# A change to a kernel

A Trainium2 kernel in Tile. Each change is traced through the code before it is run; then its result is given, and at the end why.

## The inputs

From the reference program:

~~~python
D_MODEL = 1024
BATCH = 1
SEQ = 512
DEPTH = 2
CTX_LEN = 256
GRID_W = 64
A_WIDTH = 512
A_GROUPS = 4
CHUNK = 128
B_HEADS = 8
B_QK_DIM = 64
B_V_DIM = 2 * B_QK_DIM
B_WIDTH = B_HEADS * B_V_DIM
QK_COLS = 2 * B_HEADS * B_QK_DIM
Q_BLOCK = 128
ROPE_THETA = 10000.0
C_WIDTH = 512
CONV_W = 3
N_BRANCH = 3
D_FF = 2816
EPS = 1e-6
A_U = 0
A_V = A_U + A_WIDTH
B_Q = A_V + A_WIDTH
B_K = B_Q + QK_COLS
B_V = B_K + QK_COLS
C_IN = B_V + B_WIDTH
GATE = C_IN + 3 * C_WIDTH
IN_COLS = GATE + N_BRANCH * D_MODEL
kernel_name = 'hybrid_sgu_diffattn_shortconv_dit'
_drawn_inputs = setup_inputs
def setup_inputs(seed: int = 0) -> dict:
    key = jax.random.key(seed)
    ks = jax.random.split(key, 32)
    D = D_MODEL
    def nrm(k, shape, scale):
        return jax.random.normal(k, shape, jnp.float32) * scale
    return {
        'x': nrm(ks[0], (BATCH, SEQ, D), 1.0),
        'c': nrm(ks[1], (BATCH, D), 1.0),
        'ctx': nrm(ks[2], (BATCH, CTX_LEN, D), 1.0),
        'c_ctx': nrm(ks[3], (D,), 1.0),
        'ada_w': nrm(ks[4], (DEPTH, D, 6 * D), 0.5 * D ** -0.5),
        'ada_b': nrm(ks[5], (DEPTH, 6 * D), 0.02),
        'norm1_g': 1.0 + nrm(ks[6], (DEPTH, D), 0.02),
        'norm2_g': 1.0 + nrm(ks[7], (DEPTH, D), 0.02),
        'w_in': nrm(ks[8], (DEPTH, D, IN_COLS), D ** -0.5),
        'sgu_ln_g': 1.0 + nrm(ks[9], (DEPTH, A_WIDTH), 0.02),
        'sgu_w': nrm(ks[10], (DEPTH, A_GROUPS, CHUNK, CHUNK), CHUNK ** -0.5),
        'sgu_b': 1.0 + nrm(ks[11], (DEPTH, A_GROUPS, CHUNK), 0.02),
        'q_norm_g': 1.0 + nrm(ks[12], (DEPTH, B_QK_DIM), 0.02),
        'k_norm_g': 1.0 + nrm(ks[13], (DEPTH, B_QK_DIM), 0.02),
        'lam_q1': nrm(ks[14], (DEPTH, B_QK_DIM), 0.1),
        'lam_k1': nrm(ks[15], (DEPTH, B_QK_DIM), 0.1),
        'lam_q2': nrm(ks[16], (DEPTH, B_QK_DIM), 0.1),
        'lam_k2': nrm(ks[17], (DEPTH, B_QK_DIM), 0.1),
        'subln_g': 1.0 + nrm(ks[18], (DEPTH, B_V_DIM), 0.02),
        'conv_w': nrm(ks[19], (DEPTH, CONV_W, C_WIDTH), CONV_W ** -0.5),
        'w_br_a': nrm(ks[20], (DEPTH, A_WIDTH, D), A_WIDTH ** -0.5),
        'w_br_b': nrm(ks[21], (DEPTH, B_WIDTH, D), B_WIDTH ** -0.5),
        'w_br_c': nrm(ks[22], (DEPTH, C_WIDTH, D), C_WIDTH ** -0.5),
        'w_out': nrm(ks[23], (DEPTH, D, D), D ** -0.5),
        'ffn_up': nrm(ks[24], (DEPTH, D, 2 * D_FF), D ** -0.5),
        'ffn_conv_w': nrm(ks[25], (DEPTH, CONV_W, 2 * D_FF), CONV_W ** -0.5),
        'ffn_conv_b': nrm(ks[26], (DEPTH, 2 * D_FF), 0.02),
        'ffn_down': nrm(ks[27], (DEPTH, D_FF, D), D_FF ** -0.5),
    }
def setup_inputs(seed=0):
    import zlib
    import numpy as np
    out = dict(_drawn_inputs(seed))
    spreads = {}
    factors = {'norm1_g': 4.613,
     'norm2_g': 17.838,
     'sgu_ln_g': 50.845,
     'sgu_b': 50.054,
     'q_norm_g': 32.15,
     'k_norm_g': 27.687,
     'lam_q1': 3.558,
     'lam_k1': 11.266,
     'lam_q2': 3.613,
     'lam_k2': 4.852,
     'subln_g': 200.0,
     'ffn_conv_b': 21.031}
    for name, (base, spread) in spreads.items():
        noise = np.random.default_rng([zlib.crc32(name.encode()), seed]).standard_normal(out[name].shape)
        drawn = base * np.exp(spread * noise) if base else spread * noise
        out[name] = __import__('jax').numpy.asarray(drawn.astype(out[name].dtype))
    for name, factor in factors.items():
        out[name] = (out[name] * factor).astype(out[name].dtype)
    return out
~~~

## The kernel

This version passes the check below. Parts that the changes do not touch are left out, as marked.

~~~python
import math
from contextlib import ExitStack
from itertools import islice
import numpy as np
import concourse.bass as bass
import concourse.tile as tile
from concourse import mybir
from concourse.masks import make_identity
F32 = mybir.dt.float32
F32R = mybir.dt.float32r
I32 = mybir.dt.int32
AF = mybir.ActivationFunctionType
ALU = mybir.AluOpType
AX = mybir.AxisListType
PSUM = bass.MemoryType.PSUM
DRAM = bass.MemoryType.DRAM
NL, NC, T, D = 512, 256, 768, 1024
NH, QD, VD = 8, 64, 128
FF = 2816
NFT = FF // 128
EPS = 1e-6
GROUPS = [(0, 8), (8, 16), (16, 22)]
C_U, C_VS, C_Q, C_K, C_V, C_C, C_G = 0, 512, 1024, 2048, 3072, 4096, 5632
PC_ADAB, PC_N1, PC_N2, PC_CW, PC_FW, PC_FB, PC_SUB, PC_LNG = 0, 48, 56, 64, 76, 208, 252, 253
PC_N = 257
RW_QG, RW_KG, RW_QS, RW_KS, RW_LAM, RW_N = 0, 64, 128, 192, 256, 512
N_HALF = 2 * (NH * 3 + 12 + 4 + 4 + 24 + 8 + 8 + 8 + 44 + 24)
N_ADA = 4 * 24
N_LAST = 3
N_VS = 2
def weave(*gens, tick=lambda: None):
    act = [[g, 0.0, float(tot)] for g, tot in gens]
    while act:
        act.sort(key=lambda e: e[1] / e[2])
        e = act[0]
        try:
            e[1] += next(e[0])
        except StopIteration:
            act.remove(e)
        tick()
class Stream:
    def __init__(self, nc, dram, pool, rbufs, sbufs):
        self.nc, self.dram, self.pool = nc, dram, pool
        self.rbufs, self.sbufs = rbufs, sbufs
        self.lo_eng, self.late = nc.vector, False
        self.keys, self.loaded, self.split, self.done, self.want = [], 0, 0, 0, 0
        self.raw, self.hl, self.pend = {}, {}, []
    def load_to(self, n):
        self.want = max(self.want, min(n, N_HALF))
        while self.loaded < min(self.want, self.done + self.rbufs):
            i = self.loaded
            t = self.pool.tile([128, 1024], F32, tag="wraw", bufs=self.rbufs, name="wraw")
            self.nc.sync.dma_start(t, self.dram[i])
            self.raw[i] = t
            self.loaded += 1
    def low(self, upto=N_HALF):
        while self.pend and self.pend[0][0] <= upto:
            i, raw, hi, lo = self.pend.pop(0)
            self.lo_eng.tensor_tensor(lo, raw, hi.bitcast(F32), ALU.subtract)
            self.done += 1
        self.load_to(0)
    def split_to(self, n):
        n = min(n, N_HALF)
        while self.split < n:
# ... lines 65 to 69 left out
            hi = self.pool.tile([128, 1024], F32R, tag="whi", bufs=self.sbufs, name="whi")
            lo = self.pool.tile([128, 1024], F32R, tag="wlo", bufs=self.sbufs, name="wlo")
            self.nc.scalar.copy(hi, raw)
            self.pend.append((i, raw, hi, lo))
            self.hl[i] = (hi, lo)
# ... lines 75 to 77 left out
    def take(self, *key, ahead=1):
        i = len(self.keys)
        self.keys.append(key)
        self.split_to(i + 1 + ahead)
        self.low(i)
        self.load_to(i + 1 + ahead + self.rbufs)
        return self.hl.pop(i)
    def ahead(self):
        i = len(self.keys) + 2
        self.split_to(i)
        self.load_to(i + self.rbufs)
class Raw:
    def __init__(self, nc, dram, pool, bufs):
        self.nc, self.dram, self.pool, self.bufs, self.limit = nc, dram, pool, bufs, 0
        self.keys, self.loaded, self.raw = [], 0, {}
    def load_to(self, n):
        while self.loaded < min(n, self.limit):
            i = self.loaded
            t = self.pool.tile([128, 1024], F32, tag="araw", bufs=self.bufs, name="araw")
            self.eng.dma_start(t, self.dram[i])
            self.raw[i] = t
            self.loaded += 1
    def start(self, pool, chunks, bufs, eng):
        self.eng = eng
        self.pool, self.bufs = pool, bufs
        self.limit = len(self.keys) + 4 * chunks
        self.load_to(len(self.keys) + min(bufs, 2))
    def take(self, *key):
        i = len(self.keys)
        self.keys.append(key)
        self.load_to(i + 1)
        return self.raw.pop(i)
class Net:
    def __init__(self, tc, d, out):
        self.tc, self.nc, self.d, self.out = tc, tc.nc, d, out
        self.later, self.pre, self.cp, self.defer = [], {}, {}, None
        self.bg = iter(())
        self.np = 0
        self.sq_eng = self.nc.vector
    def rsqrt(self, pool, v, n, tag):
        y = pool.tile([128, n], F32, tag=tag + "y", bufs=1, name="rsy")
        t = pool.tile([128, n], F32, tag=tag + "t", bufs=1, name="rst")
        nv = pool.tile([128, n], F32, tag=tag + "n", bufs=1, name="rsn")
        self.rsqrt_in(y, v, t, nv)
        return y
    def rsqrt_in(self, y, v, t, nv):
        for _ in self.rsqrt_ops(y, v, t, nv):
            pass
    def rsqrt_ops(self, y, v, t, nv):
        nc = self.nc
# ... lines 128 to 132 left out
        for _ in range(3):
# ... lines 134 to 139 left out
    def tick(self, n):
        for _ in islice(self.bg, n):
            pass
    def split(self, hi, lo, x):
        self.nc.scalar.copy(hi, x)
        self.nc.vector.tensor_tensor(lo, x, hi.bitcast(F32), ALU.subtract)
    def gemm(self, w, ks, xs, segs, pss, c0=0, first=True, last=True):
# ... lines 147 to 159 left out
    def fm(self, key, ks=None, xs=None, segs=None, w=None, c0=0, ahead=True):
        segs = segs or self.segs
        w = w or self.ws.take(*key)
        pss = [self.mm.tile([128, 512], F32, tag="mm", name="mm") for _ in segs]
        self.gemm(w, ks or list(range(8)), xs or self.h, segs, pss, c0)
        if ahead:
            self.ws.ahead()
            self.flush()
        return pss
    def flush(self):
        todo, self.later = self.later, []
        for f in todo:
            f()
    def ada_fin(self, cols, l, n):
        for s, c in enumerate(cols):
            self.nc.vector.tensor_tensor(self.mod[l][s][:, 4 * n:4 * n + 4], c,
                                         self.pc[l][:, PC_ADAB + 4 * n:PC_ADAB + 4 * n + 4], ALU.add)
    def ada_pe(self, l, n):
        nc = self.nc
        ps = self.ad.tile([128, 512], F32, tag="ad", name="ad")
# ... lines 180 to 188 left out
        rows = self.small.tile([2, 512], F32, tag="adarow", bufs=1, name="adarow")
        nc.scalar.copy(rows, ps[0:2, :])
        yield 1000
        def fin():
            pt = self.ad.tile([128, 512], F32, tag="ad", name="ad")
            for i in range(4):
                nc.tensor.transpose(pt[:, 2 * i:2 * i + 2], rows[:, i * 128:(i + 1) * 128], self.ident[0:2, 0:2])
            pv = pt[:, 0:8].rearrange("p (i s) -> p s i", s=2)
            self.ada_fin([pv[:, s, :] for s in range(2)], l, n)
        yield fin
    def ada_dve(self, l, n):
        nc = self.nc
        ns = 2 if l == 0 or n < 4 else 1
        acc = [self.ast.pool.tile([128, 512], F32, tag=f"aacc{s}", bufs=2, name="aacc") for s in range(ns)]
# ... lines 203 to 215 left out
        def fin():
            pt = self.ad.tile([128, 512], F32, tag="ad", name="ad")
            for s in range(ns):
                for i in range(4):
                    nc.tensor.matmul(pt[:, 4 * s + i:4 * s + i + 1], lhsT=acc[s][:, i * 128:(i + 1) * 128],
                                     rhs=self.ones[:, 0:1], start=True, stop=True)
            self.ada_fin([pt[:, 4 * s:4 * s + 4] for s in range(ns)], l, n)
        yield fin
    def ada_rows(self, pool):
        self.srow = pool.tile([128, 1024, 2], F32, tag="srow", bufs=1, name="srow")
        self.nc.gpsimd.dma_start(self.srow.rearrange("p k s -> p (k s)"), self.sscr[0:1, :].to_broadcast([128, 2048]))
        self.junk = lambda: pool.tile([128, 512], F32, tag="junk", bufs=1, name="junk")
    def ada_t(self, l, n):
        nc = self.nc
        ns = 2 if l == 0 or n < 4 else 1
        acc = self.small.tile([128, 3, 4], F32, tag="aacc", bufs=2, name="aacc")
# ... lines 232 to 259 left out
    def scales(self, l, which):
        ns = 2 if l == 0 or which == 0 else 1
        b0 = 24 * which
        return [(self.small.tile([128, 8], F32, tag=f"A{s}", bufs=2, name="acol"), self.mod[l][s][:, b0:b0 + 8])
                for s in range(ns)]
    def scales_set(self, sc, l, which, c0=0, c1=8):
        g = (PC_N1, PC_N2)[which]
        for s, (a, _) in enumerate(sc):
            self.nc.vector.scalar_tensor_tensor(a[:, c0:c1], self.mod[l][s][:, 24 * which + 8 + c0:24 * which + 8 + c1],
                                                1.0, self.pc[l][:, g + c0:g + c1], ALU.add, ALU.mult)
    def sq_acc(self, pool, k, x, o, m):
        nc = self.nc
        if k == 0:
            if o == 0:
                self.acc = pool.tile([128, T], F32, tag="nacc", bufs=1, name="nacc")
            nc.scalar.activation(self.acc[:, o:o + m], x, AF.Square)
        else:
            if self.defer is None:
                s = pool.tile([128, T], F32, tag="nsq", bufs=2, name="nsq")[:, :m]
            else:
                s = pool.tile([128, 256], F32, tag="nsb", bufs=2, name="nsb")[:, :m]
            nc.scalar.activation(s, x, AF.Square)
            add = lambda: self.sq_eng.tensor_tensor(self.acc[:, o:o + m], self.acc[:, o:o + m], s, ALU.add)
            if self.defer is None:
                add()
            else:
                self.defer.append(add)
    def norm_stat(self, o, m, bg=False):
        nc = self.nc
        nb = m // 128
        ps = self.ad.tile([128, 512], F32, tag="ad", name="st")
# ... lines 291 to 293 left out
        v = self.small.tile([128, nb], F32, tag=f"nv{nb}", bufs=2, name="nv")
        nc.vector.tensor_scalar(v, ps[:, 0:nb], 1.0 / D, EPS, ALU.mult, ALU.add)
        if not bg:
            return self.rsqrt(self.small, v, nb, f"n{nb}")
        y, t, nv = (self.small.tile([128, nb], F32, tag=f"n{nb}{c}", bufs=1, name="rs") for c in "ytn")
        self.bg = self.rsqrt_ops(y, v, t, nv)
        return y
    def norm_rows(self, dst, r, m):
        nc = self.nc
        ps = self.ad.tile([128, 512], F32, tag="ad", name="st")
        for b in range(m // 128):
            nc.tensor.matmul(ps[:, b * 128:(b + 1) * 128], lhsT=r[:, b:b + 1].to_broadcast([128, 128]),
                             rhs=self.ident, start=True, stop=True)
        nc.scalar.copy(dst, ps[:, :m])
    def norm_h(self):
        self.h = []
        for k in range(8):
            hh = self.slots.tile([128, T], F32R, tag=f"H{2 * k}", name="hh")
            hl = self.slots.tile([128, T], F32R, tag=f"H{2 * k + 1}", name="hl")
            self.h.append((hh, hl))
    def norm_apply(self, tmp, sc, xs, rb, seg, cut=8, pre=False):
        nc = self.nc
        o, m, s = seg
        a, b = sc[s]
        def scaled(k):
            t = tmp()[:, :m]
            nc.vector.scalar_tensor_tensor(t, xs[k], a[:, k:k + 1], rb, ALU.mult, ALU.mult)
            return t
# ... lines 322 to 334 left out
    def halves(self, pkeys, segs, evac):
        ws, pss = [], []
        def step(k, part, which=None):
            o = part[0]
            for i, key in enumerate(pkeys):
# ... lines 340 to 345 left out
                if j not in pss[i]:
                    pss[i][j] = self.mm.tile([128, 512], F32, tag="mm", name="mm")
                ps = pss[i][j] if j else pss[i][0][:, o:]
                self.gemm(ws[i], [k], self.h, [part], [ps], first=(k == 0), last=(k == 7))
        def finish(part, k0):
            n = len(pkeys)
            for i, key in enumerate(pkeys):
                for k in range(k0 if type(k0) is int else k0[i], 8):
                    step(k, part, i)
                evac(key, [pss[i][j] for j in sorted(pss[i])])
                if i < n - 1:
                    self.ws.split_to(len(self.ws.keys) + i + 1)
                    self.ws.load_to(len(self.ws.keys) + i + 1 + self.ws.rbufs)
        return step, finish
    def startup(self, xp, xt, load_x, pkeys, evac):
        nc = self.nc
        pa, pb = self.parts()
        self.ast.start(xp, 2, 7, nc.sync)
        for n in (1, 1, 2, 1, 2, 1):
            for _ in range(n):
# ... lines 366 to 368 left out
        rb = xp.tile([128, T], F32, tag="rb", bufs=1, name="rb")
        ada = self.ada_chunks(self.ada_pe, [(0, 2), (0, 0)])
        g3, g1 = (self.ada_chunks(f, [(0, n)]) for f, n in ((self.ada_dve, 3), (self.ada_pe, 1)))
        def two(*gs):
            for g in gs:
                next(g)
                next(g)
        k = 0
        for i in range(16):
# ... lines 378 to 398 left out
        tmp = lambda: xp.tile([128, T], F32, tag="nsq", bufs=2, name="nt")
# ... lines 400 to 402 left out
        for _ in ada:
# ... lines 404 to 430 left out
        for _ in g1:
# ... lines 432 to 447 left out
    def parts(self):
        return [(0, 512, 0), (512, 256, 1)] if len(self.segs) == 2 else [(0, 256, 0), (256, 256, 0)]
    def boundary(self, pool, l, which, xt, pkeys, segs, evac, tail, xb=None, tmpb=None):
        parts = self.parts()
        (ao, am, _), (bo, bm, _) = parts
# ... lines 453 to 455 left out
        tmp = lambda: pool.tile([128, T], F32, tag="nsq", bufs=2, name="nt")
        rb = pool.tile([128, T], F32, tag="rb", bufs=1, name="rb")
# ... lines 458 to 464 left out
        for i, w in enumerate(ws):
            ps = self.mm.tile([128, 512], F32, tag="mm", name="mm")
            self.gemm(w, ks, xs, [parts[0]], [ps])
            resid(m0 + i, parts[0], ps)
        for i, w in enumerate(ws):
            ps = self.mm.tile([128, 512], F32, tag="mm", name="mm")
# ... lines 471 to 488 left out
        for k in range(8):
# ... lines 490 to 502 left out
            if k < 7:
                next(ga)
            for f in self.defer:
                f()
# ... lines 507 to 522 left out
        if both:
            for k in range(8):
                next(gb)
                for i, lag in enumerate((0, 2, 4)):
                    if k >= lag:
# ... lines 528 to 531 left out
    def attn_load(self, l):
        nc = self.nc
        rl = self.slots.tile([128, T], F32, tag="A7", name="rl")
        nc.gpsimd.dma_start(rl[:, 0:RW_N], self.d["rows"][l:l + 1, :].to_broadcast([128, RW_N]))
        cs = self.slots.tile([128, T], F32, tag="B0", name="cs")[:, 0:512].rearrange("p (i b c) -> p i b c", i=2, b=4)
        nc.gpsimd.dma_start(cs, self.d["rope"])
        return rl, cs
    def attn_setup(self, l, pool, rl, cs):
        nc = self.nc
        row = rl[:, 0:RW_N]
        self.cosg = pool.tile([128, 2, 8, 64], F32, tag="cosg", name="cosg")
        self.sing = pool.tile([128, 2, 8, 64], F32, tag="sing", name="sing")
        self.gqk = pool.tile([128, 2, 64], F32, tag="gqk", name="gqk")
# ... lines 545 to 553 left out
    def attn_lam(self, l, pool, rl):
        nc = self.nc
        row = rl[:, 0:RW_N]
        lt = rl[:, 512:640].rearrange("p (i c) -> p i c", i=2)
        lam = row[:, RW_LAM:RW_LAM + 256].rearrange("p (i s c) -> p i s c", i=2, s=2)
        nc.vector.tensor_tensor(lt, lam[:, :, 0, :], lam[:, :, 1, :], ALU.mult)
        ls = pool.tile([128, 2], F32, tag="ls", name="ls")
        nc.vector.tensor_reduce(ls, lt, AX.X, ALU.add)
        nc.scalar.activation(ls, ls, AF.Exp)
        self.neglam = self.small.tile([128, 1], F32, tag="neglam", bufs=2, name="neglam")
        lam_init = 0.8 - 0.6 * math.exp(-0.3 * l)
        nc.vector.tensor_scalar(self.neglam, ls[:, 1:2], ls[:, 0:1], -lam_init, ALU.subtract, ALU.add)
    def qk_proj(self, l, h, pool, st):
# ... lines 567 to 569 left out
        zs = pool.tile([128, 2, 6, 128], F32, tag="zs", bufs=1, name="zs")
        ss = pool.tile([128, 3, 8], F32, tag="ss", bufs=1, name="ss")
        def stats(c):
            q0 = 0 if l == 0 or c < 2 else 1
            sq = pool.tile([128, 2, 256], F32, tag="rt", bufs=2, name="sq")
            nc.scalar.activation(sq[:, q0:], zs[:, q0:, 2 * c:2 * c + 2, :].rearrange("p q b c -> p q (b c)"), AF.Square)
            nc.vector.tensor_reduce(ss[:, c, 4 * q0:], sq[:, q0:].rearrange("p q (s c) -> p (q s) c", c=64), AX.X, ALU.add)
        for b in range(6 if l == 0 else 4):
            ps = self.mm.tile([128, 512], F32, tag="mm", name="mm")
# ... lines 579 to 588 left out
            if b == 5:
                self.ws.ahead()
            nc.scalar.copy(zs[:, :, b, :], ps[:, :256].rearrange("p (q c) -> p q c", q=2))
            if b % 2:
                stats(b // 2)
            yield 1300
        if l == 1:
            ps = self.mm.tile([128, 512], F32, tag="mm", name="mm")
# ... lines 597 to 606 left out
            kc = pool.tile([128, 2, 4, 64], F32, tag="ry", bufs=2, name="kc").rearrange("p q s c -> p (q s c)")[:, :256]
            nc.scalar.copy(kc, ps[:, :256])
            def kc_tr():
                pt = self.mm.tile([128, 512], F32, tag="mm", name="mmT")
                for b in range(2):
                    nc.tensor.transpose(pt[:, b * 128:(b + 1) * 128], kc[:, b * 128:(b + 1) * 128], self.ident)
                nc.scalar.copy(zs[:, 1, 4:6, :], pt[:, :256].rearrange("p (b c) -> p b c", b=2))
                stats(2)
            st["kc"] = kc_tr
            yield 1300
        st["zs"], st["ss"] = zs, ss
    def qk_norm(self, l, h, pool, st):
        nc = self.nc
        ssf = st["ss"].rearrange("p c s -> p (c s)")
        if l == 1:
            nc.vector.memset(ssf[:, 16:20], 1.0)
        nc.vector.tensor_scalar(ssf, ssf, 1.0 / QD, EPS, ALU.mult, ALU.add)
        st["r"] = self.rsqrt(pool, ssf, 24, "qk")
    def qk_rope(self, l, c, pool, st):
# ... lines 626 to 631 left out
        yt = pool.tile([128, 2, 4, 64], F32, tag="ry", bufs=2, name="ry")
        y = yt[:, q0:]
        if c < 2:
            t2 = pool.tile([128, 2, 4, 64], F32, tag="rt", bufs=2, name="rt")
            cg, sg = self.cosg[:, :, 4 * c:4 * c + 4, :], self.sing[:, :, 4 * c:4 * c + 4, :]
            nc.vector.tensor_tensor(t2[:, :, :, 0:32], zn[:, :, :, 32:64], sg[:, :, :, 0:32], ALU.mult)
            nc.vector.tensor_tensor(t2[:, :, :, 32:64], zn[:, :, :, 0:32], sg[:, :, :, 32:64], ALU.mult)
            nc.vector.tensor_tensor(y, zn, cg, ALU.mult)
            nc.vector.tensor_tensor(y, y, t2, ALU.add)
        else:
            nc.vector.tensor_tensor(y, zn, self.gqk[:, q0:].unsqueeze(2).to_broadcast([128, nq, 4, 64]), ALU.mult)
        return yt, q0
    def qk_hl(self, yt, q0, pool):
        nc = self.nc
        qs = None
        if q0 == 0:
            qs = pool.tile([128, 4, 128], F32R, tag="qs", bufs=2, name="qs")
            nc.scalar.copy(qs[:, :, 0:64], yt[:, 0])
            nc.vector.tensor_tensor(qs[:, :, 64:128], yt[:, 0], qs[:, :, 0:64].bitcast(F32), ALU.subtract)
        ks = pool.tile([128, 4, 128], F32R, tag="ks", bufs=2, name="ks")
        nc.scalar.copy(ks[:, :, 0:64], yt[:, 1])
        nc.vector.tensor_tensor(ks[:, :, 64:128], yt[:, 1], ks[:, :, 0:64].bitcast(F32), ALU.subtract)
        return qs, ks
    def qk_tr(self, l, h, pool, st):
        nc = self.nc
        qT = pool.tile([128, 2, 2, T], F32R, tag="qT", bufs=1, name="qT")
        kT = [self.slots.tile([128, T], F32R, tag=f"B{1 + a}", name="kT") for a in range(2)]
        y = self.qk_rope(l, 2, pool, st)
        yield 1500
        for c in range(3):
            qs, ks = st.pop(("rope", c))
            t0 = c * 256
            for v, src in enumerate((qs, ks)):
                if src is None:
                    continue
                pt = self.mm.tile([128, 512], F32R, tag="mm", name="mmT")
# ... lines 668 to 671 left out
                if v == 0:
                    nc.scalar.copy(qT[:, 0, :, t0:t0 + 256], pf.rearrange("p (a t) -> p a t", a=2))
                    for i, j in ((0, 64), (64, 0)):
                        nc.sync.dma_start(qT[i:i + 64, 1, :, t0:t0 + 256].bitcast(F32),
                                          qT[j:j + 64, 0, :, t0:t0 + 256].bitcast(F32))
                else:
                    for a in range(2):
                        nc.scalar.copy(kT[a][:, t0:t0 + 256], pf[:, 256 * a:256 * a + 256])
            if c == 0:
                st["rope", 2] = self.qk_hl(*y, pool)
            yield 1700
        st["q"], st["k"] = qT, kT
    def v_proj(self, l, h, pool, st):
        nc = self.nc
        w = self.ws.take("v", l, h)
        zv = self.slots.tile([128, T], F32, tag="B0", name="zv")
        for o, m, _ in ((0, 512, 0), (512, 256, 1)):
            ps = self.mm.tile([128, 512], F32, tag="mm", name="mm")
# ... lines 690 to 693 left out
            if o:
                self.ws.ahead()
            nc.scalar.copy(zv[:, o:o + m], ps[:, :m])
            yield 2.6 * m
        st["zv"] = zv
    def v_tr(self, l, h, pool, st):
        nc = self.nc
        zv = st["zv"]
        vh = pool.tile([128, 6, 128], F32R, tag="vh", bufs=1, name="vh")
        vl = pool.tile([128, 6, 128], F32R, tag="vl", bufs=1, name="vl")
        st["vh"], st["vl"] = vh, vl
        for b0, nb in ((0, 4), (4, 2)):
            pt = self.mm.tile([128, 512], F32, tag="mm", name="mmT")
            for b in range(nb):
                nc.tensor.transpose(pt[:, b * 128:(b + 1) * 128], zv[:, (b0 + b) * 128:(b0 + b + 1) * 128], self.ident)
            pv = pt[:, :nb * 128].rearrange("p (b e) -> p b e", b=nb)
            nc.scalar.copy(vh[:, b0:b0 + nb, :], pv)
            nc.vector.tensor_tensor(vl[:, b0:b0 + nb, :], pv, vh[:, b0:b0 + nb, :].bitcast(F32), ALU.subtract)
            yield 430
    def c_first(self, key, pss, segs):
        _, l, b, i = key
        nc = self.nc
        if b == 1:
            self.cp[i] = self.slots.tile([128, T], F32, tag=("A4", "A5")[i], name="cp")
        for (o, m, _), ps in zip(segs, pss):
            p = self.cp[i][:, o:o + m]
            if b == 1:
                nc.scalar.copy(p, ps[:, :m])
            else:
                nc.vector.tensor_tensor(p, p, ps[:, :m], ALU.mult)
    def c_fill(self, l, pool, scr):
        nc = self.nc
        segs = self.segs
        n = sum(s[1] for s in segs)
        pc = self.pc[l]
        def half(b, i, evac, kind="c", mid=None):
            w = self.ws.take(kind, l, b, i) if kind == "c" else self.ws.take(kind, l, i)
            for o, m, _ in segs:
                ps = self.mm.tile([128, 512], F32, tag="mm", name="mm")
                for q in range(4):
                    self.gemm(w, [2 * q, 2 * q + 1], self.h, ((o, m, 0),), (ps,), first=(q == 0), last=(q == 3))
                    if mid and q == 2:
                        mid((o, m, 0))
                    if q == 3:
                        if o == segs[-1][0]:
                            self.ws.ahead()
                        evac(o, m, ps)
                    yield 2.6 * m
        def mul(dst):
            def f(o, m, ps):
                nc.vector.tensor_tensor(dst[:, o:o + m], dst[:, o:o + m], ps[:, :m], ALU.mult)
            return f
        ps = self.cp
        def first(i):
            ps[i] = self.slots.tile([128, T], F32, tag="B7", name="cp")
            return half(1, i, lambda o, m, q: nc.scalar.copy(ps[i][:, o:o + m], q[:, :m]))
        for i in range(4):
            if i > 1:
                yield first(i)
            if i:
                yield half(2, i, mul(ps[i]))
            c = pool().tile([128, T], F32, tag="cc", bufs=1, name="cc")
            def conv(seg):
                self.conv(c, ps[i], [pc[:, PC_CW + 4 * j + i:PC_CW + 4 * j + i + 1] for j in range(3)], None, [seg])
            yield half(0, i, mul(c), mid=conv)
            nc.sync.dma_start(scr[i][:, :n], c[:, :n])
        self.vg = []
        for i in range(N_VS):
            v = self.slots.tile([128, T], F32, tag=("B0", "B7")[i], name="vg")
            self.vg.append(v)
            yield half(0, i, lambda o, m, q: nc.scalar.copy(v[:, o:o + m], q[:, :m]), "vs")
    def scores(self, pool, st, t0, k0, nk):
        nc = self.nc
        mn = self.small.tile([128, 2], F32, tag="mn", bufs=2, name="mn")
        col = t0 // 128 * 8 + st["h"]
        sm = self.sm0[:, col:col + 1], self.small.tile([128, 1], F32, tag="sm", bufs=2, name="sm")
        p, ss = [], []
        for a in range(2):
            if a == 0 or nk > 512:
                s = self.sp.tile([128, 1024], F32, tag="S", name="S")
            c0 = a * nk if nk <= 512 else 0
            for v in range(2):
                for o in range(0, nk, 512):
                    m = min(512, nk - o)
                    nc.tensor.matmul(s[:, c0 + o:c0 + o + m], lhsT=st["q"][:, v, a, t0:t0 + 128],
                                     rhs=st["k"][a][:, k0 + o:k0 + o + m], start=(v == 0), stop=(v == 1))
            ss.append(s[:, c0:c0 + nk])
        if nk <= 256:
            nc.vector.tensor_reduce(mn, s[:, :2 * nk].rearrange("p (a k) -> p a k", a=2), AX.X, ALU.min)
        for a in range(2):
            if nk > 256:
                nc.vector.tensor_reduce(mn[:, a:a + 1], ss[a], AX.X, ALU.min)
            if self.np % 3 < 2:
                pa = self.slots.tile([128, T], F32, tag=f"B{3 + 2 * (self.np % 3) + a}", name="pa")
            else:
                pa = pool.tile([128, T], F32, tag=f"p{a}", bufs=1, name="pa")
            nc.scalar.activation(pa[:, :nk], ss[a], AF.Exp, bias=mn[:, a:a + 1], scale=-1.0,
                                 accum_out=sm[a])
            p.append(pa)
        self.np += 1
        return p, sm, nk
    def combine(self, p, sm, nk):
        nc = self.nc
        rc = self.small.tile([128, 1], F32, tag="rc", bufs=2, name="rc")
        nc.vector.reciprocal(rc, sm[1])
        c1 = self.small.tile([128, 1], F32, tag="c1", bufs=2, name="c1")
        nc.vector.scalar_tensor_tensor(c1, sm[0], self.neglam, rc, ALU.mult, ALU.mult)
        nc.vector.scalar_tensor_tensor(p[1][:, :nk], p[1][:, :nk], c1, p[0][:, :nk], ALU.mult, ALU.add)
        return p[1]
    def to_at(self, st, a, nk, j, pool):
        nc = self.nc
        if j == 0:
            st["ah"] = pool.tile([128, 6, 256], F32R, tag="ah", bufs=1, name="ah")
            st["al"] = pool.tile([128, 6, 256], F32R, tag="al", bufs=1, name="al")
        for b0 in range(0, nk // 128, 4):
            nb = min(4, nk // 128 - b0)
            pt = self.mm.tile([128, 512], F32, tag="mm", name="mmT")
# ... lines 811 to 814 left out
            dl = st["al"][:, b0:b0 + nb, j * 128:j * 128 + 128]
            nc.scalar.copy(dh, pv)
            nc.vector.tensor_tensor(dl, pv, dh.bitcast(F32), ALU.subtract)
    def av(self, st, kt0, nkt, yb, t0):
        nc = self.nc
        po = self.mm.tile([128, 512], F32, tag="mm", name="mmT")
        for i in range(nkt):
            vh, vl = st["vh"][:, kt0 + i, :], st["vl"][:, kt0 + i, :]
            nc.tensor.matmul(po[:, :256], lhsT=vh, rhs=st["ah"][:, i, :], start=(i == 0), stop=False)
            nc.tensor.matmul(po[:, :256], lhsT=vh, rhs=st["al"][:, i, :], start=False, stop=False)
            nc.tensor.matmul(po[:, :256], lhsT=vl, rhs=st["ah"][:, i, :], start=False, stop=(i == nkt - 1))
        nc.scalar.copy(yb[:, t0:t0 + 256], po[:, :256])
    def attn(self, l, h, pool, st):
        yb = self.slots.tile([128, T], F32, tag=f"A{h}", name="yb")
# ... lines 829 to 835 left out
        for i in range(n + 4):
# ... lines 837 to 850 left out
            yield left
    @staticmethod
    def attn_costs(l):
        return [1500] * 4 + [2500] * 4 if l else [2000] * 10
    def subln(self, l, pool):
        nc = self.nc
        segs = self.segs
# ... lines 858 to 860 left out
        zsel = pool.tile([128, T], F32R, tag="yk", name="zsel")
        nc.vector.memset(zsel.bitcast(F32)[:, 0:256], 0.0)
        nc.vector.memset(zsel.bitcast(F32)[:, 127:128], 1.0)
        def square(h):
            q = self.slots.tile([128, T], F32, tag=("B6", "B1")[h % 2], name="ssq")
            nc.scalar.activation(q[:, :n], self.yb[h][:, :n], AF.Square)
            hi = pool.tile([128, T], F32R, tag="yk", name="sqh")
            lo = pool.tile([128, T], F32R, tag="yk", name="sql")
            self.split(hi[:, :n], lo[:, :n], q[:, :n])
            sq[h] = hi, lo
# ... lines 871 to 873 left out
        pss = [self.ad.tile([128, 512], F32, tag="ad", name="ssum") for _ in segs]
# ... lines 875 to 882 left out
        v = pool.tile([128, T], F32, tag="yk", name="srs")
        for (o, m, _), ps in zip(segs, pss):
            nc.vector.tensor_scalar(v[0:8, o:o + m], ps[0:8, :m], 1.0 / VD, None, ALU.mult)
        yield 1500
        pt = self.ad.tile([128, 512], F32, tag="ad", name="ssum")
        for b in range(nb):
            nc.tensor.transpose(pt[:, b * 8:b * 8 + 8], v[0:8, b * 128:(b + 1) * 128], self.ident[0:8, 0:8])
        v2 = pool.tile([128, T], F32, tag="yk", name="srs")
        vv, w, t, nv = (v2[:, 64 * i:64 * i + 8 * nb] for i in range(4))
        y = pool.tile([128, T], F32, tag="yk", name="sry")[:, :n].rearrange("p (b c) -> p b c", c=128)
# ... lines 893 to 900 left out
        rr = self.slots.tile([128, T], F32R, tag="B7", name="rr")
        for o, m, _ in segs:
            pt = self.ad.tile([128, 512], F32, tag="ad", name="ssum")
            for b in range(m // 128):
                nc.tensor.transpose(pt[:, b * 128:(b + 1) * 128], y[:, o // 128 + b, :], self.ident)
            nc.scalar.copy(rr[:, o:o + m], pt[:, :m])
            nc.vector.tensor_tensor(rr[32:40, o:o + m], pt[32:40, :m], rr[32:40, o:o + m].bitcast(F32), ALU.subtract)
        self.rr = rr
    def subln_apply(self):
        nc = self.nc
        for h in range(8):
            sel = self.sel2[:, h:h + 1].to_broadcast([128, 128])
            for o, m, _ in self.segs:
                ps = self.mm.tile([128, 512], F32, tag="mm", name="mm")
                nc.tensor.matmul(ps[:, :m], lhsT=sel, rhs=self.rr[:, o:o + m], start=True, stop=True)
                nc.vector.scalar_tensor_tensor(self.yb[h][:, o:o + m], self.yb[h][:, o:o + m], self.subg,
                                               ps[:, :m], ALU.mult, ALU.mult)
            yield 15000
    def conv(self, dst, src, w, bias, segs, srcs=None):
        nc = self.nc
        for i, (o, m, _) in enumerate(segs):
            s = src[:, o:o + m] if srcs is None else srcs[i][:, :m]
            if bias is None:
                nc.scalar.activation(dst[:, o:o + m], s, AF.Identity, scale=w[1])
            else:
                nc.scalar.activation(dst[:, o:o + m], s, AF.Identity, scale=w[1], bias=bias)
            nc.vector.scalar_tensor_tensor(dst[:, o + 1:o + m], s[:, :m - 1], w[0], dst[:, o + 1:o + m],
                                           ALU.mult, ALU.add)
            nc.vector.scalar_tensor_tensor(dst[:, o:o + m - 1], s[:, 1:], w[2], dst[:, o:o + m - 1],
                                           ALU.mult, ALU.add)
    def load_c(self, l, pool, scr):
# ... lines 932 to 934 left out
        def load(i):
            c = self.slots.tile([128, T], F32, tag=("B0", "B2", "B3", "B0")[i], name="cl")
            self.nc.gpsimd.dma_start(c[:, :n], scr[i][:, :n])
            cl.append(c)
        for i in range(3):
            load(i)
        yield 1000
        for i in range(4):
            c = cl[i]
            yh = pool.tile([128, T], F32R, tag="yk", name="yh")
            yl = pool.tile([128, T], F32R, tag="yk", name="yl")
# ... lines 946 to 950 left out
    def branch_a(self, l, pool):
        nc = self.nc
        segs = self.segs
# ... lines 954 to 956 left out
        wst = pool.tile([128, 4, 128], F32, tag="wst", name="wst")
        nc.gpsimd.dma_start(wst, self.d["wst"][l])
        bb = pool.tile([128, 4, 128], F32, tag="bb", name="bb")
# ... lines 960 to 963 left out
        for i in range(N_VS, 4):
            pv = self.fm(("vs", l, i))
            v = self.slots.tile([128, T], F32, tag=f"B{i}", name="vg")
# ... lines 967 to 970 left out
        vt = pool.tile([128, 6, 512], F32, tag="vt", name="vt")
        mv = pool.tile([128, 6, 2], F32, tag="mv", name="mv")
        self.ya = []
        us = {}
        def ugate(g):
            pu = self.fm(("u", l, g))
            u = self.slots.tile([128, T], F32, tag=("B4", "B5")[g % 2], name="ug")
            for (o, m, _), ps in zip(segs, pu):
                nc.scalar.activation(u[:, o:o + m], ps[:, :m], AF.Gelu_apprx_tanh)
            us[g] = u
        ugate(0)
        yield 7800
        for b in range(nb):
            pt = self.mm.tile([128, 512], F32, tag="mm", name="mm")
            for i in range(4):
                nc.tensor.transpose(pt[:, i * 128:(i + 1) * 128], vg[i][:, b * 128:(b + 1) * 128], self.ident)
            nc.scalar.copy(vt[:, b, :], pt)
            st6 = pool.tile([128, 6], F32, tag="st6", bufs=2, name="st6")
            nc.vector.bn_stats(st6, vt[:, b, :])
            nc.vector.bn_aggr(mv[:, b, :], st6)
        ve = pool.tile([128, nb], F32, tag="ve", name="ve")
# ... lines 992 to 997 left out
        for g in range(4):
            mx = self.slots.tile([128, T], F32, tag=("B6", "B1")[g % 2], name="mx")
            lng = pc[:, PC_LNG + g:PC_LNG + g + 1]
            for o, m, _ in segs:
                ps = self.mm.tile([128, 512], F32, tag="mm", name="mm")
# ... lines 1003 to 1010 left out
            yh = pool.tile([128, T], F32R, tag="yk", name="yh")
            yl = pool.tile([128, T], F32R, tag="yk", name="yl")
            self.split(yh[:, :n], yl[:, :n], mx[:, :n])
            self.ya.append((yh, yl))
            if g == 0:
                lc = self.load_c(l, pool, self.cscr)
                next(lc)
            if g + 2 < 4:
                ugate(g + 2)
                yield 7800
        for _ in lc:
            pass
        yield 1300
    def gate(self, l, b, j, pool):
        nc = self.nc
        pg = self.fm(("g", l, b, j))
        s = pool.tile([128, T], F32, tag="t1", bufs=2, name="sg")
        for (o, m, _), ps in zip(self.segs, pg):
            nc.scalar.activation(s[:, o:o + m], ps[:, :m], AF.Sigmoid)
        return s
    def merge_ac(self, l, pool):
        nc = self.nc
        segs = self.segs
        n = sum(s[1] for s in segs)
        self.mp = []
        for j in range(8):
            sa = self.gate(l, 0, j, pool)
            yield 7800
            sc = self.gate(l, 2, j, pool)
            yield 7800
            w = self.ws.take("wac", l, j)
            pa = self.fm(None, ks=[0, 1, 2, 3], xs=self.ya, w=w, c0=0)
            mp = self.slots.tile([128, T], F32, tag=f"B{j}", name="mp")
# ... lines 1044 to 1051 left out
    def merge_b(self, l, pool):
        nc = self.nc
        segs = self.segs
        n = sum(s[1] for s in segs)
        ybs = []
        for h in range(8):
            yh = pool.tile([128, T], F32R, tag="yk", name="ybh")
            yl = pool.tile([128, T], F32R, tag="yk", name="ybl")
# ... lines 1060 to 1062 left out
        for j in range(8):
            sb = self.gate(l, 1, j, pool)
            yield 7800
            pb = self.fm(("wb", l, j), xs=ybs)
# ... lines 1067 to 1069 left out
            mh = self.slots.tile([128, T], F32R, tag=f"A{j}", name="mh")
            ml = self.slots.tile([128, T], F32R, tag=f"B{j}", name="ml")
            self.split(mh[:, :n], ml[:, :n], sb[:, :n])
            self.m.append((mh, ml))
            yield 7800
    def residual(self, dst, x, ps, g, j, seg):
        _, m, s = seg
        self.nc.vector.scalar_tensor_tensor(dst, ps[:, :m], self.mod[self.l][s][:, g + j:g + j + 1], x,
                                            ALU.mult, ALU.add)
    def w_out(self, l, pool, xt):
        def resid(j, p, ps):
            x = xt[j][:, p[0]:p[0] + p[1]]
            self.residual(x, x, ps, 16, j, p)
            self.sq_acc(pool, j, x, *p[:2])
        for j in range(8 - N_LAST):
            po = self.fm(("wo", l, j), xs=self.m)
            for s, ps in zip(self.segs, po):
                resid(j, s, ps)
        return [("wo", l, j) for j in range(8 - N_LAST, 8)], list(range(8)), self.m, resid
    def up(self, pool, l, v, j, pu):
        pc = self.pc[l]
        c = pool.tile([128, T], F32, tag=f"c{v}", bufs=2, name="cv")
        f = NFT * v + j
        self.conv(c, None, [pc[:, PC_FW + 44 * q + f:PC_FW + 44 * q + f + 1] for q in range(3)],
                  pc[:, PC_FB + f:PC_FB + f + 1], self.segs, pu)
        return c
    def ffn(self, l, pool, resid):
        nc = self.nc
        segs = self.segs
        n = sum(s[1] for s in segs)
        pc = self.pc[l]
        for gi, (j0, j1) in enumerate(GROUPS):
            act = []
            for j in range(j0, j1):
                cs = []
                for v in range(2):
                    c = self.pre.pop((v, j), None)
                    early = c is not None
                    if not early:
                        c = self.up(pool, l, v, j, self.fm(("up", l, v, j)))
                    cs.append(c)
                    if v == 0:
                        self.later.append(lambda c=c: nc.scalar.activation(c[:, :n], c[:, :n], AF.Silu))
                        yield 50 if early else 7800
                def glu(cs=cs, i=j - j0):
                    nc.gpsimd.tensor_tensor(cs[1][:, :n], cs[1][:, :n], cs[0][:, :n], ALU.mult)
                    ah = self.slots.tile([128, T], F32R, tag=f"A{i}", name="ah")
                    al = self.slots.tile([128, T], F32R, tag=f"B{i}", name="al")
                    self.split(ah[:, :n], al[:, :n], cs[1][:, :n])
                    act.append((ah, al))
# ... lines 1120 to 1126 left out
            for w in ws:
                pds.append([self.mm.tile([128, 512], F32, tag="mm", name="mm") for _ in segs])
# ... lines 1129 to 1141 left out
    def run(self):
        tc, nc, d = self.tc, self.nc, self.d
        S_FULL, S_LAT = ((0, 512, 0), (512, 256, 1)), ((0, 512, 0),)
        def psum_all():
            es = ExitStack()
            self.ad = es.enter_context(tc.tile_pool(name="ad", bufs=2, space=PSUM))
            self.mm = es.enter_context(tc.tile_pool(name="mm", bufs=6, space=PSUM))
            return es
        def run(g):
            for _ in g:
                pass
        with tc.tile_pool(name="const", bufs=1) as const, tc.tile_pool(name="w", bufs=1) as wp, \
                tc.tile_pool(name="slots", bufs=1) as slots, tc.tile_pool(name="scr", bufs=1, space=DRAM) as scr:
            self.slots, self.small = slots, const
            cc = const.tile([128, 8, 2], F32, name="cc")
            nc.scalar.dma_start(cc, d["cc"])
            self.silu = const.tile([128, 8, 2], F32, name="silu")
            nc.scalar.activation(self.silu, cc, AF.Silu)
            self.sscr = scr.tile([1, 2048], F32, name="sscr")
# ... lines 1161 to 1163 left out
            self.ident = const.tile([128, 128], F32, name="ident")
            make_identity(nc, self.ident)
            self.identr = const.tile([128, 128], F32R, name="identr")
            nc.scalar.copy(self.identr, self.ident)
            self.sel2 = const.tile([128, 8], F32R, name="sel2")
            nc.vector.tensor_tensor(self.sel2, self.ident[:, 0:8], self.ident[:, 32:40], ALU.add)
            self.ones = const.tile([128, 128], F32, name="ones")
            nc.vector.memset(self.ones, 1.0)
            self.pc, self.mod = [], []
            for l in range(2):
                t = const.tile([128, PC_N], F32, name=f"pc{l}")
                nc.scalar.dma_start(t, d["pcol"][l])
                self.pc.append(t)
                self.mod.append([const.tile([128, 48], F32, name=f"mod{l}{s}") for s in range(2)])
            xscr = scr.tile([8, 128, NL], F32, name="xscr")
            cscr = self.cscr = scr.tile([4, 128, T], F32, name="cscr")
            self.yb = [None] * 8
            self.sm0 = const.tile([128, 48], F32, name="sm0")
            xpool = tc.tile_pool(name="x0", bufs=1)
# ... lines 1183 to 1185 left out
            def load_x():
                t = xp.tile([128, T], F32, tag=f"x{len(xt)}", name="x")
                nc.sync.dma_start(t, d["xT"][len(xt)])
                xt.append(t)
# ... lines 1190 to 1195 left out
            for l in range(2):
# ... lines 1197 to 1199 left out
                if l:
                    gb = self.boundary(xp, l, 0, xt, ckeys(l), segs, lambda key, pss: self.c_first(key, pss, S_LAT), self.tail, xb,
                                       lambda: ap.tile([128, 512], F32, tag="rt", bufs=2, name="nt"))
# ... lines 1203 to 1207 left out
                with tc.tile_pool(name="attn", bufs=1) as ap, tc.tile_pool(name="pmm", bufs=4, space=PSUM) as self.mm, \
                        tc.tile_pool(name="ps", bufs=2, space=PSUM) as self.sp:
# ... lines 1210 to 1212 left out
                    def fill(count):
                        while count:
                            g = next(cgen, None)
                            if g is None:
                                return
                            yield from g
                            count -= 1
# ... lines 1220 to 1239 left out
                    def turn(h):
                        weave((self.qk_tr(l, h, ap, st[h]), 6800), (fill(1), chalf), tick=tick)
                        run(self.v_tr(l, h, ap, st[h]))
# ... lines 1243 to 1263 left out
                self.subg = const.tile([128, 1], F32, tag="subg", bufs=1, name="subg")
                nc.vector.tensor_scalar(self.subg, self.pc[l][:, PC_SUB:PC_SUB + 1], 1.0 - lam_init, None, ALU.mult)
                with tc.tile_pool(name="yk", bufs=16) as yk:
                    class PP:
                        def __init__(self, tmp):
                            self.tmp = tmp
                        def tile(self, shape, dt, tag=None, bufs=None, name=None):
                            if tag == "yk":
                                return yk.tile(shape, dt, tag=tag, name=name)
                            return self.tmp.tile(shape, dt, tag=tag, bufs=bufs or 1, name=name)
                    with tc.tile_pool(name="tmpa", bufs=1) as tmp:
                        pp = PP(tmp)
                        weave((self.branch_a(l, pp), 62000 - 7800 * N_VS), (self.subln(l, pp), 20000))
                    with tc.tile_pool(name="tmpb", bufs=1) as tmp:
                        pp = PP(tmp)
                        def merge():
                            yield from self.merge_ac(l, pp)
                            yield from self.merge_b(l, pp)
# ... lines 1282 to 1284 left out
                xpool = tc.tile_pool(name=f"x{l + 1}", bufs=1)
# ... lines 1286 to 1288 left out
                for k in range(8):
                    t = xp.tile([128, T], F32, tag=f"x{k}", name="x")
# ... lines 1291 to 1293 left out
                with tc.tile_pool(name="ff", bufs=1) as fp:
                    def evac(key, pss):
                        self.pre[key[2:]] = self.up(fp, l, *key[2:], pss)
                    self.boundary(xp, l, 1, xt, [("up", l, 0, 0), ("up", l, 1, 0), ("up", l, 0, 1)], self.segs, evac, tail)
                    xb = []
                    def resid(mt, s, ps, last, l=l):
                        o, m, _ = s
                        x = y = xt[mt][:, o:o + m]
                        if last and l == 0 and o:
                            if not xb:
                                for tag in ("A6", "B6", "B7"):
                                    t = slots.tile([128, T], F32, tag=tag, name="xb")
# ... lines 1306 to 1322 left out
def build(nc, shapes):
    d = {n: nc.dram_tensor(n, s, F32, kind="ExternalInput").ap() for n, s in shapes.items()}
    out = nc.dram_tensor("outT", (8, 128, NL), F32, kind="ExternalOutput").ap()
    with tile.TileContext(nc) as tc:
        net = Net(tc, d, out)
        with tc.manual_schedule():
            net.run()
    return net
SHAPES = {
# ... lines 1332 to 1334 left out
def d_perm():
    return np.array([a * 32 + s * 16 + f for s in range(2) for a in range(2) for f in range(16)])
def rope_tables():
    tok = np.arange(NL)
    pos = np.stack([tok // 64, tok % 64], 1).astype(np.float32)
    inv = (np.float32(10000.0) ** (-np.arange(16, dtype=np.float32) / np.float32(16))).astype(np.float32)
    ang = (pos[:, :, None] * inv).reshape(NL, 32).astype(np.float64)
    cos, sin = np.cos(ang).astype(np.float32), np.sin(ang).astype(np.float32)
    c = np.concatenate([cos, cos], 1)
    s = np.concatenate([-sin, sin], 1)
    t = np.stack([c, s], 0).reshape(2, 4, 128, 64)
    return np.ascontiguousarray(t.transpose(2, 0, 1, 3))
def ktile(a):
    k, n = a.shape[0] // 128, a.shape[1]
    return a.reshape(k, 128, n).transpose(1, 0, 2).reshape(128, k * n)
# ... lines 1350 to 1385 left out
def cols(a):
    return a.reshape(-1, 128).T
# ... lines 1388 to 1418 left out
def kernel(**inputs):
    import concourse.bacc as bacc
    from concourse.bass_utils import run_bass_kernel_spmd
    x = {n: np.asarray(a) for n, a in inputs.items()}
    nc = bacc.Bacc("TRN2", target_bir_lowering=False, num_devices=1)
    net = build(nc, SHAPES)
    r = run_bass_kernel_spmd(nc, [layout(x, net)], core_ids=[0])
    o = r.results[0]["outT"]
    return np.ascontiguousarray(o.reshape(D, NL).T).reshape(1, NL, D)
~~~

## The check

Each version is built for the chip and then run in the instruction-level simulator with its race detector on. The run must end, and the outputs must be finite and agree with the reference within bounds. A version can fail by a data race, a semaphore race, a deadlock, NaN or inf, wrong values, a read of memory that it has not written, or a refusal by the build. The simulator fills memory that was never written with NaN and refuses most reads of bytes that still belong to an earlier tile. Tile gives a tile its slot at its first write; tiles of one tag take their slots in the order in which the code first writes them, while other ready work may be reordered; a deadlock over slots is found when the kernel is built. The race detector takes semaphore waits and drains, with what follows from them, as order. Queue order serves between TensorE's matmuls and transposes, except in the row-tile case below; on another engine it does not order a compute instruction's write after an earlier compute instruction's read, whatever the distance. It also counts as data races, when nothing orders them, two engines on one PSUM bank and 32-partition quadrant, reads included; two matmuls from different row tiles of one tiling mode into one bank and quadrant; and two Pool instructions in which different Q7 cores both read or both write the same 16 partitions, the cores being counted from each operand's start partition. A wait on an engine's compute instruction covers its earlier compute instructions. Most reads of SBUF or PSUM bytes last written under another tensor's name are refused, padding included.

## Change 1, to the kernel above

~~~diff
--- before.py
+++ after.py
@@ -111,7 +111,7 @@
     def __init__(self, tc, d, out):
         self.tc, self.nc, self.d, self.out = tc, tc.nc, d, out
         self.later, self.pre, self.cp, self.defer = [], {}, {}, None
-        self.bg = iter(())
+        self.bg = self.convs = iter(())
         self.np = 0
         self.sq_eng = self.nc.vector
     def rsqrt(self, pool, v, n, tag):
@@ -752,11 +752,22 @@
                 yield first(i)
             if i:
                 yield half(2, i, mul(ps[i]))
-            c = pool().tile([128, T], F32, tag="cc", bufs=1, name="cc")
-            def conv(seg):
+            g = self.slots.tile([128, T], F32, tag="A6" if i < 3 else "A7", name="cg")
+            def conv(c, seg, g=g, i=i):
+                o, m, _ = seg
                 self.conv(c, ps[i], [pc[:, PC_CW + 4 * j + i:PC_CW + 4 * j + i + 1] for j in range(3)], None, [seg])
-            yield half(0, i, mul(c), mid=conv)
-            nc.sync.dma_start(scr[i][:, :n], c[:, :n])
+                nc.vector.tensor_tensor(c[:, o:o + m], c[:, o:o + m], g[:, o:o + m], ALU.mult)
+                if seg is segs[-1]:
+                    nc.sync.dma_start(scr[i][:, :n], c[:, :n])
+            def convs(conv=conv):
+                c = pool().tile([128, T], F32, tag="cc", bufs=1, name="cc")
+                for seg in segs:
+                    yield conv(c, seg)
+            yield half(0, i, lambda o, m, q: nc.scalar.copy(g[:, o:o + m], q[:, :m]))
+            self.convs = convs()
+            if i == 3:
+                for _ in self.convs:
+                    pass
         self.vg = []
         for i in range(N_VS):
             v = self.slots.tile([128, T], F32, tag=("B0", "B7")[i], name="vg")
@@ -848,6 +859,8 @@
                 sc[i] = self.scores(pool, st, *seq[i])
             if 0 <= i - 1 < n:
                 am[i - 1] = self.combine(*sc.pop(i - 1))
+            if i in (1, 2):
+                next(self.convs, None)
             yield left
     @staticmethod
     def attn_costs(l):
~~~

### Trace

1. The hunks, in order.
   - `__init__`: `self.convs` starts as the same empty iterator as `self.bg`.
   - `c_fill`: a new tile `g`, [128, 768] F32, takes slots tag A6 for i = 0, 1, 2 and A7 for i = 3. The b = 0 half is now copied to `g` by ScalarE. The convolution, the product with `g` and the DMA to `scr[i]` move into a generator, `convs`. Its tile `c` keeps tag "cc" with one slot.
   - `attn`: at loop indices 1 and 2, one `next(self.convs, None)` runs.

2. The empty iterator. `iter(())` bound to two names yields nothing from either. `self.bg` is later rebound alone, in `norm_stat`, and `next(self.convs, None)` has a default. The first hunk is harmless.

3. Order in which `c_fill` hands out halves. By hand: i=0 gives half 1 = (0,0). i=1 gives half 2 = (2,1) and half 3 = (0,1). i=2 gives half 4 = `first(2)`, half 5 = (2,2), half 6 = (0,2). i=3 gives half 7 = `first(3)`, half 8 = (2,3), half 9 = (0,3). Then `vs` gives halves 10 and 11. The total is 11.

4. When is `self.convs` set? The line `self.convs = convs()` follows `yield half(0, i, ...)`. `fill` does `g = next(cgen, None)`, then `yield from g`, then `count -= 1`. So the code after that yield runs only at the next request. convs(0) is set at request 2, convs(1) at request 4, convs(2) at request 7. For i=3 it is set and exhausted at request 10.

5. Late binding. `conv` binds `g=g, i=i`, `convs` binds `conv=conv`, and `ps` is `self.cp`, indexed by the bound i. So convs(2) reads `ps[2]` and its own `g`, not later ones. The evacuation lambda sees the current `g`, since the half is consumed before the loop moves on. No name is wrong.

6. Operands of the new product. `c` and `g` are both SBUF F32 with 128 partitions starting at partition 0, on VectorE. Two SBUF inputs starting in one quadrant are what the Trainium skill's VectorE page asks for. ScalarE reading a PSUM tile into SBUF is legal. For l=0 the segments are (0,512) and (512,256), so both parts of `g` are written before any conv. For l=1 there is only (0,512), and `scr[i][:, :n]` has n = 512.

7. Are both segments run? With l=0, `convs` yields twice and `attn` offers indices 1 and 2: the second `next` runs segment 2 and, through `seg is segs[-1]`, the DMA. One head is enough. With l=1 one `next` does everything. The `next` calls that run the segments must fall between set and replacement.

8. Placement of the halves. The printed `turn(h)` has `weave((self.qk_tr(l, h, ap, st[h]), 6800), (fill(1), chalf), tick=tick)`, one half per turn. The main loop (1243 to 1263) and the prelude before `turn` are left out. Eight turns carry eight halves if every head has a turn; three are placed in unseen lines. Tag B0 of `vg[0]` is also `zv`'s tag, which suits the last `vs` halves lying beside the last head. A prelude with half 1, turn h with half h+2, and halves 10 and 11 in the last attention is consistent with this, but is an inference.

9. Tag A6. In that placement `g` for i=0 is written in half 1 and read in attn(0), after request 2 in turn(0). `g` for i=1 is written in half 3, turn(1), after those reads, and is read in attn(2). `g` for i=2 is written in half 6, turn(4), and read in attn(5). `yb` of head 6 takes A6 in attn(6). The order holds.

10. Tag A7. `rl` is the earlier user, in `attn_setup` and `attn_lam`, before the heads. `g` for i=3 is written in half 9, and its convs run at request 10. `yb` of head 7 is first written by `av`'s copy, several steps into attn(7). A request at the start of that weave comes first. This closes under the inferred placement only.

11. Tags A4 and A5. `cp[0]` and `cp[1]` sit there, as `c_first` says, and `yb[4]`, `yb[5]` follow. Their last readers are now convs(0) in attn(0) and convs(1) in attn(2), both before head 4.

12. Tag B7. `first(i)` does `ps[i] = self.slots.tile([128, T], F32, tag="B7", name="cp")` for i = 2 and i = 3, and `slots` is opened with `bufs=1`. Before the change, `ps[2]` had its last read in `mid=conv` of half 6, ahead of half 7. Now that read sits in convs(2). Is it still ahead of the first write of `ps[3]`?
    Request 7 runs, in one resumption of `cgen`: `self.convs = convs()`, then `yield first(3)`. `convs()` only creates the generator; nothing in it is issued. Half 7 then steps q = 0, 1, 2, 3 on segment (0,512), and at q == 3 calls `evac`, which is `nc.scalar.copy(ps[3][:, o:o + m], ...)`, the first write under B7.
    The only drain for i=2 is `next(self.convs, None)` inside `attn`.

13. Could an `attn` step fall inside half 7? `turn`'s weave names two generators, `qk_tr` and `fill(1)`, and `weave` returns only when both are exhausted. Neither calls `convs`. `tick` is hidden; `Net.tick` advances `self.bg`, which the printed code fills with `rsqrt_ops`. So when half 7 lies in any turn, `ps[3]` is written before the read of `ps[2]` is issued. It would be safe only if half 7 were woven with an `attn`: indices 1 and 2 would then come at roughly 0.1 and 0.2 of the work, while the fourth step of the half starts near 0.5. With one half per turn, half 7 falls in turn(5) and convs(2) in attn(5). A prelude of two halves moves it to turn(4), with the same result.

14. What follows. The copy into `ps[3]` needs the single B7 slot, released only after all accessors of `ps[2]`. One of these is `nc.scalar.activation(dst..., s, AF.Identity, scale=w[1])` in `self.conv`, issued later on ScalarE, the queue of the waiting copy. The Trainium skill's PSUM page calls the ScalarE queue strict FIFO, so the activation cannot pass the copy: copy waits for release, release waits for the activation, activation sits behind the copy. With `tc.manual_schedule()` the written order is kept. The build finds that slot cycle.

15. Remaining places. "cc" has one slot; its next user comes after the DMA read of the previous one, which the semaphores from Tile order. `load_c` reads `scr` long after. `vg[1]` takes B7 after convs(3) is exhausted at request 10, since i=3 is drained explicitly. That drain protects `ps[3]`; `ps[2]` has no counterpart.

16. Weighing. Names, operands, A6, A7, A4 and A5 close. The B7 reuse does not: the deferred read of `ps[2]` comes after the first write of `ps[3]` wherever half 7 belongs to a turn. The remaining doubt is the unseen main loop. The forecast is a deadlock over the B7 slot, found at build.

Verdict before the run: it deadlocks (chance of passing: 17 in 100).

### Result

The version deadlocked.

~~~text
DeadlockException: Deadlock detected!
Tile cp_4238 (needed by I-4300, InstTensorCopy from kernel.py::749) is waiting for a slot of tag 'B7' of pool 'slots' (bufs=1); all of that tag's slots are held by cp_2282.
Tile mmT_4350 (needed by I-4351, InstMatmult from kernel.py::708) is waiting for a slot of tag 'mm' of pool 'pmm' (bufs=4); all of that tag's slots are held by mmT_4308, mmT_4316, mm_4239, mm_4301.
If the tiles on a line above must be live at the same time, raise bufs= for their tag or give some of them another tag.
  line 1437, in kernel: net = build(nc, SHAPES)
  line 1339, in build: with tile.TileContext(nc) as tc:
~~~

## Trying a fix

Steps 12 to 14 found this fault. I-4300, at line 749, is ScalarE's first copy into `cp_4238`, which is `ps[3]`; the B7 holder `cp_2282` is `ps[2]`. The `mmT_4350` line, four "mm" slots held, is likely a consequence. Exchanging the tags of `ps[3]` and the last `g` keeps the deferral.

~~~diff
--- before.py
+++ after.py
@@ -746,5 +746,5 @@
         ps = self.cp
         def first(i):
-            ps[i] = self.slots.tile([128, T], F32, tag="B7", name="cp")
+            ps[i] = self.slots.tile([128, T], F32, tag="B7" if i < 3 else "A7", name="cp")
             return half(1, i, lambda o, m, q: nc.scalar.copy(ps[i][:, o:o + m], q[:, :m]))
         for i in range(4):
@@ -753,5 +753,5 @@
             if i:
                 yield half(2, i, mul(ps[i]))
-            g = self.slots.tile([128, T], F32, tag="A6" if i < 3 else "A7", name="cg")
+            g = self.slots.tile([128, T], F32, tag="A6" if i < 3 else "B7", name="cg")
             def conv(c, seg, g=g, i=i):
                 o, m, _ = seg
~~~

`ps[3]` takes A7 after `rl` is done, and `g` for i = 3 takes B7 in half 9, likely after attn(5) has read `ps[2]`. Both end with the explicit drain at request 10, ahead of `vg[1]` and, likely, `yb[7]`. No tag or byte is added. The risk is the left-out loop: request 10 must precede the first write of `yb[7]`, a condition the change already had. Chance of passing: 82 in 100.

The patched version passed the check.

The pass confirms that exchanging the tags removes the slot cycle and that no second fault stops the check; the patched version was not run on a chip. It cures the fault and keeps every deferral into `attn`, giving up nothing of the change. The placement of half 9, `rl` and `yb[7]` in the left-out loop was inferred; the pass bears out the order but shows no placement. The two hunks were tested only together.

## Why change 1 failed

The message shows the slot of `ps[2]` still held when `ps[3]` needs it. A slot is freed only after every accessor of its old tile, and the deadlock fits step 14: the later read of `ps[2]` on ScalarE does not pass the waiting copy. Under `tc.manual_schedule()`, a deferred read on the engine of the next first write under its one-slot tag must therefore be issued before that write.

Before the change, `mid=conv` inside half 6 issued the last reads of `ps[2]` ahead of half 7, so the "B7" slot was free for `ps[3]`.

On a chip. The build stops while the instructions are being ordered, so no program exists and nothing reaches a chip.

The trace in hindsight. Steps 12 to 14 decided it, resting on the request count of step 4, which recounts correctly: convs(2) is set at request 7. One phrase in step 13 is wrong: "Neither calls `convs`". `fill(1)` drives `c_fill`, which calls `convs()` there and drains it for i=3; what holds is that it does not drain it for i=2. The conclusion stands.

The placement in steps 8 to 10 was an inference over left-out lines. I-4351, from the transpose in `v_tr`, which `turn` runs after its weave, supports half 7 lying in a turn; which turn is not shown. Step 10's order on A7 matters to the patched version too, since `ps[3]` now lies there; its pass bears that order out, and the order on A6 with it.

To carry over. When reads of a tile are moved into a generator drained elsewhere, and the tag has one slot, find when the generator is installed and when it issues the last of those reads. Compare that with the next first write under the tag, remembering that code after a `yield` waits for the next request. With more slots, compare it with the first write that needs the old tile's slot.
